# A change to a kernel

A Trainium2 kernel in Tile. Each change is traced through the code before it is run; then its result is given, and at the end why.

## The inputs

From the reference program:

~~~python
D_MODEL = 1024
BATCH = 1
SEQ = 512
DEPTH = 2
RMS_EPS = 1e-6
LN_EPS = 1e-5
MIX_WIDTH = D_MODEL
POOL_WIDTH = MIX_WIDTH // 2
POOL_WINDOWS = (2, 4, 8, 16)
POOL_GROUPS = len(POOL_WINDOWS)
POOL_GROUP_DIM = POOL_WIDTH // POOL_GROUPS
SSM_WIDTH = MIX_WIDTH - POOL_WIDTH
SSM_GROUP_DIM = 16
SSM_GROUPS = SSM_WIDTH // SSM_GROUP_DIM
SSM_STATE = 64
DT_MIN = 0.001
DT_MAX = 0.1
CONV_CHANNELS = D_MODEL
CONV_KERNEL = 31
N_EVEN = (DEPTH + 1) // 2
N_ODD = DEPTH // 2
HEAD_DIM = 64
D_FF = 2816
ROPE_THETA = 10000.0
NORM_EPS = 1e-6
NEG_INF = -1e30
A_HEADS = 4
A_VDIM = 2 * HEAD_DIM
A_OUT = A_HEADS * A_VDIM
A_QBLOCK = 128
A_SIZES = (2 * A_HEADS * HEAD_DIM, 2 * A_HEADS * HEAD_DIM, A_OUT)
A_COLS = sum(A_SIZES)
B_HEADS = 8
B_DIM = B_HEADS * HEAD_DIM
B_W_RANK = 64
B_A_RANK = 64
B_G_RANK = 128
B_GN_EPS = 64e-5
B_SIZES = (B_DIM, B_DIM, B_DIM, B_W_RANK, B_A_RANK, B_G_RANK)
B_COLS = sum(B_SIZES)
AB_COLS = A_COLS + B_COLS
C_HEADS = 8
C_KV_GROUPS = 2
CMP_BLOCK = 32
def setup_inputs(seed=0):
    out = dict(first_inputs(seed))
    for name, value in second_inputs(seed + 1).items():
        if name != "x":
            out[name + "_2"] = value
    return out
def setup_inputs(seed=0):
    import zlib
    import numpy as np
    out = dict(_drawn_inputs(seed))
    spreads = {}
    factors = {'ssm_a_re': 64.0,
     'conv_ln_b': 4.896,
     'ffa_norm_2': 4.165,
     'ffb_norm_2': 5.979,
     'diff_subln_2': 21.805,
     'rwkv_a0_2': 3.754,
     'rwkv_kk_2': 5.02,
     'rwkv_ka_2': 2.889,
     'rwkv_lnw_2': 33.538,
     'rwkv_lnb_2': 34.207,
     'nsa_pe_k_2': 64.0,
     'nsa_pe_v_2': 34.576,
     'mlstm_conv_b_2': 64.0,
     'mlstm_ig_b_2': 64.0,
     'mlstm_norm_2': 64.0,
     'final_norm_2': 7.474,
     'ssm_b_re': 2.973,
     'ssm_b_im': 2.998,
     'ssm_c_re': 2.967,
     'ssm_c_im': 2.964,
     'cd_w_in_2': 4.65,
     'cd_w_out_2': 3.624,
     'nsa_w1_k_2': 8.0,
     'nsa_w2_k_2': 8.0,
     'nsa_w1_v_2': 5.131,
     'nsa_w2_v_2': 3.847,
     'mlstm_conv_w_2': 8.0,
     'mlstm_fg_b_2': 8.0}
    for name, (base, spread) in spreads.items():
        noise = np.random.default_rng([zlib.crc32(name.encode()), seed]).standard_normal(out[name].shape)
        drawn = base * np.exp(spread * noise) if base else spread * noise
        out[name] = jnp.asarray(drawn.astype(out[name].dtype))
    for name, factor in factors.items():
        out[name] = (out[name] * factor).astype(out[name].dtype)
    return out
~~~

## The kernel

This version passes the check below. Parts that the changes do not touch are left out, as marked.

~~~python
import math
from contextlib import ExitStack
import numpy as np
import concourse.bass as bass
import concourse.tile as tile
from concourse import mybir
from concourse.masks import make_identity
F32 = mybir.dt.float32
F16 = mybir.dt.float16
AF = mybir.ActivationFunctionType
ALU = mybir.AluOpType
PSUM = bass.MemoryType.PSUM
DRAM = bass.MemoryType.DRAM
P = 128
T = 512
D = 1024
KD = D // P
FF = 2816
KF = FF // P
WS = 64.0
IWS = 1.0 / WS
FS = 16.0
# ... lines 23 to 29 stand in the diff
def _chunks(w, cols, c=P):
    k = w.shape[0] // P
    w = w[:, cols].reshape(k, P, -1, c)
    return np.ascontiguousarray(w.transpose(2, 1, 0, 3)).reshape(-1, P, k * c)
def _pv(v):
    return np.ascontiguousarray(v.reshape(-1, P).T)
def _cols(*spans):
    return np.concatenate([np.arange(a, b) for a, b in spans])
def _layout(inp):
# ... lines 39 to 79 left out
    A = 1536
# ... lines 81 to 116 left out
def _consts():
# ... lines 118 to 136 left out
    o["c_cnt"] = np.broadcast_to(np.stack([1.0 / np.minimum(pos, w) for w in WINDOWS])[None], (P, 4, 16))
    blk = (p[:, None] // 64) == (p[None, :] // 64)
    o["c_bo"] = blk.astype(np.float32)
    o["c_bo2"] = (p[:, None] // 64 == np.arange(2)[None, :]).astype(np.float32)
    r, t64 = p[:, None] % 64, np.arange(64)[None, :]
# ... lines 142 to 148 stand in the diff
        self.tc, self.nc, self.A, self.out = tc, tc.nc, A, out
        self.taps = taps or {}
        nc = self.nc
        pool = lambda *a, **k: ctx.enter_context(tc.tile_pool(*a, **k))
        self.cp = pool(name="cp", bufs=1)
        self.wst = pool(name="wst", bufs=3)
        self.wsp = pool(name="wsp", bufs=3)
        self.hp = pool(name="hp", bufs=2)
        self.nk = pool(name="nk", bufs=2)
        self.rb = self.inv = self.fn = None
        self.stream = ""
        self.dr = pool(name="dr", bufs=1, space=DRAM)
        cp = self.cp
# ... lines 162 to 165 left out
        self.ident = cp.tile([P, P], F32, name="ident")
# ... lines 167 to 173 left out
    def const(self, pool, name, shape):
        t = pool.tile(shape, F32, name=name)
        self.nc.scalar.dma_start(t, self.A[name])
        return t
# ... lines 178 to 183 left out
    def aux(self):
        n = "a" + self.stream
        return self.pp.tile([P, T], F32, name=n, bufs=self.banks[n])
# ... lines 187 to 189 left out
    def small(self, shape, name, bufs=2):
        return self.nk.tile(shape, F32, name=name + self.stream, bufs=bufs)
# ... lines 192 to 194 left out
    def wload(self, src):
# ... lines 196 to 199 left out
        wh = self.wsp.tile([P, 1024], F16, name="wh")
        nc.scalar.activation(wh[:, :n], st[:, :n], AF.Copy, scale=WS)
# ... lines 202 to 207 stand in the diff
    def form1(self, src, kn, xh, xl):
        wh, wl = self.wload(src)
        ps = self.mm()
        for k in range(kn):
            s = slice(k * P, (k + 1) * P)
            self.nc.tensor.matmul(ps, wh[:, s], xh[:, k], start=(k == 0), stop=False)
            self.nc.tensor.matmul(ps, wh[:, s], xl[:, k], start=False, stop=False)
            self.nc.tensor.matmul(ps, wl[:, s], xh[:, k], start=False, stop=(k == kn - 1))
        return ps
    def form2(self, src, kn, xh, xl, dst, c=P):
        wh, wl = self.wload(src)
        wh = wh[:, :kn * c].rearrange("p (k c) -> p k c", k=kn)
        wl = wl[:, :kn * c].rearrange("p (k c) -> p k c", k=kn)
        ps = self.mm()[:, :4 * c].rearrange("p (t c) -> p t c", t=4)
        for t in range(4):
            s = slice(t * P, (t + 1) * P)
            for k in range(kn):
                self.nc.tensor.matmul(ps[:, t], xh[:, k, s], wh[:, k], start=(k == 0), stop=False)
                self.nc.tensor.matmul(ps[:, t], xh[:, k, s], wl[:, k], start=False, stop=False)
                self.nc.tensor.matmul(ps[:, t], xl[:, k, s], wh[:, k], start=False, stop=(k == kn - 1))
        self.nc.vector.tensor_tensor(dst, ps, self.rhoc.unsqueeze(2).to_broadcast([P, 4, c]), op=ALU.mult)
# ... lines 229 to 231 left out
        ps = self.aux()
# ... lines 233 to 239 left out
    def rstd(self, s, n, eps):
        nc = self.nc
        ps = self.aux()
# ... lines 243 to 245 left out
        nc.vector.tensor_scalar(r, ps[:, :4], 1.0 / n, eps, op0=ALU.mult, op1=ALU.add)
        return self.rows(self.pow(r, -0.5), range(4))
    def moments(self):
        nc = self.nc
# ... lines 250 to 256 stand in the diff
        ps = self.aux()
        for j in range(4):
            t = slice(j * P, (j + 1) * P)
            nc.tensor.matmul(ps[:, j:j + 1], s[:, t], self.ones, start=True, stop=False)
            nc.tensor.matmul(ps[:, j:j + 1], q[:, t], self.ones, start=False, stop=True)
        v = self.cp.tile([P, 4], F32, name="nv", bufs=4)
        nc.vector.tensor_scalar(v, ps[:, :4], 1.0 / D, 1e-6, op0=ALU.mult, op1=ALU.add)
# ... lines 264 to 270 stand in the diff
        nc = self.nc
        V = nc.vector
        g = self.norms[:, i]
        if self.fn is not None:
# ... lines 275 to 284 stand in the diff
                V.scalar_tensor_tensor(h, self.x[:, m], g[:, m:m + 1], self.rb, op0=ALU.mult, op1=ALU.mult)
            self.split(hh[:, m], hl[:, m], h, V if m >= 6 else None)
        v = self.moments()
        r = self.pow(v, -0.5)
        t = self.cp.tile([P, 4], F32, name="rhoc", bufs=2)
# ... lines 290 to 293 left out
        if self.fn is not None:
            R = self.rows(r, range(4))
# ... lines 296 to 303 left out
        self.rb = self.spread(r, "rb")
        inv = self.cp.tile([P, 4], F32, name="inv", bufs=2)
        nc.gpsimd.tensor_tensor(inv, v, self.plus[:, :4], op=ALU.pow)
        self.inv = inv
        return hh, hl
    def norm_out(self, i, dst):
# ... lines 310 to 321 stand in the diff
        with ExitStack() as c:
            self.psum(c, mm=6, a=2)
            fp = c.enter_context(self.tc.tile_pool(name="fp", bufs=1))
            fw = c.enter_context(self.tc.tile_pool(name="fw", bufs=2))
            hh, hl = self.norm(ni)
            fh = fp.tile([P, KF, T], F16, name="fh")
# ... lines 328 to 361 left out
        V = self.nc.vector
# ... lines 363 to 366 left out
        V.tensor_scalar(k, k, 12582912.0, None, op0=ALU.subtract)
# ... lines 368 to 373 left out
        V.tensor_scalar(k, k, 127.0, 8388608.0, op0=ALU.add, op1=ALU.mult)
        V.tensor_copy(ki, k)
        V.scalar_tensor_tensor(out, p, 1.0, ki.bitcast(F32), op0=ALU.add, op1=ALU.mult)
    def s5_params(self, sp, tp):
        nc, A = self.nc, self.A
        V, G = nc.vector, nc.gpsimd
        S = {}
# ... lines 381 to 386 left out
        sm = lambda n, *s: sp.tile([P] + list(s or (16,)), F32, name=n)
# ... lines 388 to 399 left out
        V.tensor_scalar(k, k, 12582912.0, None, op0=ALU.subtract)
# ... lines 401 to 410 left out
        cs = S["cs"] = sm("cs", 7, 16)
# ... lines 412 to 433 left out
        kr, ki, k1, k2 = sm("kr"), sm("ki"), sm("k1"), sm("k2")
# ... lines 435 to 452 left out
    def s5_tables(self, S, q, qp, tp):
        nc = self.nc
        V, G = nc.vector, nc.gpsimd
        R = {}
        gs = slice(4 * q, 4 * q + 4)
        pr, pi, bb = S["pr"], S["pi"], S["bb"]
        R["a8"] = qp.tile([P, 4, 64], F32, name="a8")
# ... lines 460 to 476 left out
        V.tensor_tensor(CR, pw(pr), cb(0), op=ALU.mult)
        G.tensor_tensor(w[0], pw(pi), cb(1), op=ALU.mult)
        V.tensor_sub(CR, CR, w[0])
        V.tensor_tensor(CI, pw(pi), cb(0), op=ALU.mult)
        G.tensor_tensor(w[1], pw(pr), cb(1), op=ALU.mult)
        f = lambda t: t.rearrange("p g j h -> p (g j h)")
        V.scalar_tensor_tensor(f(CI), f(CI), -1.0, f(w[1]), op0=ALU.mult, op1=ALU.subtract)
        ps = self.aux()[:, :P]
# ... lines 485 to 489 left out
        kt = tp.tile([P, P], F32, name="kt")
# ... lines 491 to 493 left out
        Tm = R["T"] = qp.tile([P, 8, P], F32, name="Tm")
# ... lines 495 to 515 left out
    def s5_scan(self, R, q, ud, yd, qp, ek):
        nc = self.nc
        V, G = nc.vector, nc.gpsimd
# ... lines 519 to 526 left out
        ps = self.aux().rearrange("p (r a b) -> p r a b", r=2, a=4)
        for part in range(2):
            for g in range(4):
                for h in range(2):
                    hs = slice(h * 64, (h + 1) * 64)
# ... lines 532 to 536 left out
        V.tensor_tensor(u[0], xr, ct, op=ALU.mult)
        V.tensor_tensor(u[1], xi, st, op=ALU.mult)
        V.tensor_tensor(u[2], xi, ct, op=ALU.mult)
        V.tensor_tensor(u[3], xr, st, op=ALU.mult)
# ... lines 541 to 556 left out
            nc.tensor.matmul(ps[:, g // 2], R["T"][:, g], Ug[:, g], start=True, stop=False)
# ... lines 558 to 567 left out
    def even(self):
        nc, A = self.nc, self.A
        V, G = nc.vector, nc.gpsimd
        with ExitStack() as c:
            open_ = lambda n, b=1: c.enter_context(self.tc.tile_pool(name=n, bufs=b))
# ... lines 573 to 579 left out
            vec = self.const(sp, "ev_vec", [P, 2, 4])
            hh, hl = self.norm(0)
            S = self.s5_params(sp, tp)
# ... lines 583 to 585 left out
            cs = lambda t: t.rearrange("p (c s) -> p c s", s=8)
            for m in range(4):
                ps = self.form1(A["ev_in"][m], KD, hh, hl)
                V.tensor_mul(uS[:, m].rearrange("p s c -> p c s"), cs(ps), cs(self.rho))
                nc.sync.dma_start(ud[m].rearrange("g h s c -> (g h) s c"), uS[:, m])
            ys = []
            self.stream = "q"
            for q in range(4):
# ... lines 594 to 601 stand in the diff
                G.memset(u[:, 0:16], 0.0)
                self.scaled(u[:, 16:], ps)
# ... lines 604 to 619 left out
                V.scalar_tensor_tensor(z, pp, vec[:, 0, g:g + 1], z, op0=ALU.mult, op1=ALU.mult)
                self.split(yh[:, g], yl[:, g], z)
            zs = []
            for i in range(4):
                ps = self.form1(A["ev_in"][12 + i], KD, hh, hl)
                z = sp.tile([P, T], F32, name=f"zs{i}")
# ... lines 626 to 633 stand in the diff
                self.split(vh[:, m], vl[:, m], v, V)
            tc8 = lambda t: t.rearrange("p (t c) -> p c t", t=8)
            for i in range(4):
                pv = self.form1(A["glu"][2 * i], 4, vh, vl)
                pg = self.form1(A["glu"][2 * i + 1], 4, vh, vl)
# ... lines 639 to 646 left out
    def odd(self):
        nc, A = self.nc, self.A
        V, G = nc.vector, nc.gpsimd
        with ExitStack() as c:
            open_ = lambda n, b=1: c.enter_context(self.tc.tile_pool(name=n, bufs=b))
# ... lines 652 to 655 left out
            vec = self.const(sp, "od_vec", [P, 3, 8])
            mo = sp.tile([P, P], F32, name="mo")
            G.memset(mo, 1.0 / D)
            hh, hl = self.norm(1)
            V.tensor_scalar(taps, taps, 0.5, None, op0=ALU.mult)
            cs, zs = [None] * 8, [None] * 8
            gs = [sp.tile([P, 32 + T], F32, name=f"g{i}") for i in range(8)]
# ... lines 663 to 673 left out
            def conv(i, nv):
                cv = cs[i] = sp.tile([P, T], F32, name=f"cv{i}")
                bias = vec[:, 0, i:i + 1]
# ... lines 677 to 705 left out
            nc.scalar.activation(m0, mean, AF.Copy, scale=2.0)
            for i in range(8):
                late(i)
            dm = self.aux()
            s = self.nk.tile([P, T], F32, name="nsum", bufs=1)
# ... lines 711 to 728 stand in the diff
                nc.scalar.activation(t, cs[m], AF.Silu, bias=vec[:, 2, m:m + 1])
                V.tensor_mul(t, t, zs[m])
                self.split(yh[:, m], yl[:, m], t)
            self.stream = ""
            self.project_out("od_out", yh, yl)
    def rope(self, tk, dst, src, cs, tag="swap"):
        nc = self.nc
        sw = tk.tile([P, T], F32, name="swap", tag=tag)
        for j in range(4):
            nc.sync.dma_start(sw[j * 32:(j + 1) * 32], src[(j ^ 1) * 32:(j ^ 1) * 32 + 32])
        nc.gpsimd.tensor_mul(dst, src, cs[:, 0])
        nc.gpsimd.tensor_mul(sw, sw, cs[:, 1])
# ... lines 741 to 753 stand in the diff
        cols = slice(i * P, (i + 1) * P)
        hs = (slice(0, 64), slice(64, 128))
        tt = lambda name: tk.tile([P, T], F32, name=name)
# ... lines 757 to 766 stand in the diff
        V.tensor_scalar(ld, ld, cd, cd, op0=ALU.mult, op1=ALU.add)
        lc = tt("tb")
# ... lines 769 to 771 left out
        nc.scalar.activation(px, ld, AF.Exp)
        pi = tt("tc")
# ... lines 774 to 819 stand in the diff
                for j in range(4):
                    ch = 4 * e + j
                    nc.tensor.matmul(ps[:, j * P:(j + 1) * P], BK[hs[hb], ch // 2, (ch % 2) * P:(ch % 2) * P + P],
                                     KR[hs[hb], :, ch * 64:ch * 64 + 64], start=True, stop=True)
# ... lines 824 to 827 left out
        Lb = wk.tile([64, 16, 16], F32, name="Lb")
        bd = self.dr.tile([8, 8, 16, 16], F32, name=f"bd{i}")
        for kb in range(8):
            q, e, n = slice(16 * kb, 16 * kb + 16), kb // 4, 16 * (kb % 4)
            src = SL[q].rearrange("p h (a e) t -> p (h a) e t", e=2)[:, :, e, n:n + 16]
            (nc.sync if kb % 2 else nc.scalar).dma_start(bd[:, kb].rearrange("u s t -> s u t"), src)
# ... lines 834 to 849 stand in the diff
            w = tmp[:, :n * m].rearrange("p (a b) -> p a b", a=n)
            V.tensor_tensor(w, Lb[:, j, m:].unsqueeze(2).to_broadcast([64, n, m]),
                            xb[:, j, :m].unsqueeze(1).to_broadcast([64, n, m]), op=ALU.mult)
            V.tensor_tensor(xb[:, m:, :m], xb[:, m:, :m], w, op=ALU.subtract)
        V.tensor_copy(Xb[:, 1], xb.rearrange("p i c -> p c i"))
        xd = self.dr.tile([2, 8, 8, 16, 16], F32, name=f"xd{i}")
        for a in range(2):
            (nc.sync if a else nc.scalar).dma_start(xd[a].rearrange("u k r c -> (u k) (r c)"), Xb[:, a])
        for kb in range(8):
# ... lines 859 to 864 stand in the diff
            ps = c8(self.aux())
            for hb, pr, e, u in units:
                nc.tensor.matmul(ps[hs[e], u], SL[hs[e], hb, 2 * pr + e], X[hs[e], 0, u], start=True, stop=True)
            V.tensor_mul(Tt, ps, K["inv"][:, lv].unsqueeze(1).to_broadcast([P, 8, 64]))
            if lv == 0:
# ... lines 870 to 873 left out
            for hb, pr, e, u in units:
                nc.tensor.matmul(p2[hs[e], u], Tt[hs[e], u], X[hs[e], 1, u], start=True, stop=True)
            if lv == 0:
                V.tensor_sub(X[:, 0], X[:, 0], ps)
            V.tensor_sub(X[:, 1], X[:, 1], p2)
        ps = c8(self.aux())
# ... lines 880 to 899 stand in the diff
            pr, e, cc = ch // 2, ch % 2, slice(ch * 64, ch * 64 + 64)
            o = hs[e]
            un = Un[o, pr].rearrange("p h b -> p (h b)")
            if S is None:
                V.tensor_scalar(UV[o, ch], un, -1.0, None, op0=ALU.mult)
# ... lines 905 to 908 left out
            if ch < 7:
# ... lines 910 to 915 left out
                for b in hs:
                    if S is None:
                        V.tensor_scalar(n[b, b], ps[b, b], pcn[b, ch:ch + 1], None, op0=ALU.mult)
                    else:
                        V.scalar_tensor_tensor(n[b, b], ps[b, b], pcn[b, ch:ch + 1], d[b, b], op0=ALU.mult, op1=ALU.add)
            for hb, b in enumerate(hs):
                nc.tensor.matmul(py[b, cc], UV[:, ch, b], SA[:, hb, ch], start=(ch == 0), stop=False)
# ... lines 923 to 943 stand in the diff
            nc.tensor.matmul(ps[:, 2 * j:2 * j + 2], s[:, j * P:(j + 1) * P], bo2, start=True, stop=True)
# ... lines 945 to 951 stand in the diff
            nc.tensor.transpose(ps[:, j * P:(j + 1) * P], rb[:, 2 * j:2 * j + 2].rearrange("p a b -> p (a b)"), self.ident)
        return ps
    def diff_head(self, h, K, dk, yh, yl, q, k, vt):
        nc = self.nc
        V, G = nc.vector, nc.gpsimd
        o = dk.tile([P, 4, P], F32, name="do")
        ss = dk.tile([P, 4], F32, name="dss")
# ... lines 959 to 966 stand in the diff
                ps = self.aux()[:, :n]
                nc.tensor.matmul(ps, q[b, qt * P:(qt + 1) * P], k[b, :n], start=True, stop=True)
                pe.append(self.soft(dk, ps, mask, n, mx[:, cp:cp + 1], ls[:, cp:cp + 1], tag=f"pe{cp}"))
            V.reciprocal(ls, ls)
            V.tensor_mul(ls[:, 1:2], ls[:, 1:2], K["lamf"])
            G.tensor_scalar(pe[1][:, :n], pe[1][:, :n], ls[:, 1:2], None, op0=ALU.mult)
            V.scalar_tensor_tensor(pe[0][:, :n], pe[0][:, :n], ls[:, 0:1], pe[1][:, :n], op0=ALU.mult, op1=ALU.subtract)
            ps = self.aux()
            for kt in range(qt + 1):
# ... lines 976 to 986 stand in the diff
        V.tensor_mul(o, o, r.unsqueeze(2).to_broadcast([P, 4, P]))
# ... lines 988 to 994 stand in the diff
        nc, A = self.nc, self.A
        V, G = nc.vector, nc.gpsimd
        with ExitStack() as c:
            open_ = lambda n, b=1: c.enter_context(self.tc.tile_pool(name=n, bufs=b))
# ... lines 999 to 1001 left out
            tk = open_("m_t")
            wk = open_("m_w")
            dk = open_("m_d")
            K = {}
            K["vec"] = self.const(sp, "rk_vec", [P, 7, 4])
            mu = self.const(sp, "ab_mu", [P, 14])
            K["bo"] = self.const(sp, "c_bo", [P, P])
# ... lines 1009 to 1015 stand in the diff
            K["causal"] = self.const(sp, "c_causal", [P, T])
            cs = self.const(sp, "c_rope", [P, 2, T])
            sub = self.const(sp, "subln", [P, 1])
            lam = sp.tile([64, 4], F32, name="lam")
            nc.scalar.dma_start(lam, A["lam"])
# ... lines 1021 to 1023 left out
            hh, hl = self.norm(4)
            for n, j in (("w0h", 0), ("a0h", 1)):
                K[n] = sp.tile([P, 4], F32, name=n)
                V.tensor_scalar(K[n], K["vec"][:, j], 0.5, None, op0=ALU.mult)
# ... lines 1028 to 1037 left out
            le = sp.tile([P, 2], F32, name="le")
            nc.scalar.activation(le, ps[:, :2], AF.Exp)
            K["lamf"] = sp.tile([P, 1], F32, name="lamf")
# ... lines 1041 to 1056 stand in the diff
                    shifted(ps, n, t)
                    if n == 0:
                        nc.scalar.activation(K["wa"][0:64], t[0:64], AF.Tanh)
                        V.tensor_copy(K["wa"][64:128], t[64:128])
                    else:
                        nc.scalar.activation(K["gs"], t, AF.Tanh, scale=0.5)
# ... lines 1063 to 1092 stand in the diff
        V = nc.vector
        g32 = K["g32"]
        pi, pf = self.aux(), self.aux()
        for t in range(4):
            nc.tensor.transpose(pi[0:4, t * P:(t + 1) * P], g32[:, t, 24:28], self.ident)
# ... lines 1098 to 1103 left out
        nc.scalar.activation(e, e, AF.Exp, scale=-1.0)
        V.tensor_scalar(e, e, 1.0, None, op0=ALU.add)
        nc.scalar.activation(e, e, AF.Ln)
        V.scalar_tensor_tensor(x, x, 0.0, e, op0=ALU.min, op1=ALU.subtract)
        one = r4("gone", "raw")
        V.memset(one, 1.0)
        V.tensor_tensor_scan(b, one, x, 0.0, op0=ALU.mult, op1=ALU.add)
# ... lines 1111 to 1114 left out
        ps = self.aux()
# ... lines 1116 to 1122 left out
    def compress(self, s, K, sp, cw, zt):
        nc, A = self.nc, self.A
        V, G = nc.vector, nc.gpsimd
        zs = cw.tile([P, 2, T], F32, name="zst")
        for g in range(2):
            gs = slice(g * 64, g * 64 + 64)
# ... lines 1129 to 1138 left out
        ps = self.acc()
# ... lines 1140 to 1151 left out
        V.tensor_scalar(u, u, 0.044715, 1.0, op0=ALU.mult, op1=ALU.add)
        V.tensor_mul(u, u, x)
        nc.scalar.activation(u, u, AF.Tanh, scale=math.sqrt(2.0 / math.pi))
        hid = t("ch")
        V.scalar_tensor_tensor(hid, u, 1.0, x, op0=ALU.add, op1=ALU.mult)
        ps = self.aux()
        if s == "k":
# ... lines 1159 to 1163 left out
            cs = self.const(cw, "c_rope_c", [P, 2, 31])
# ... lines 1165 to 1181 left out
    def nsa_pair(self, i, K, nk, yh, yl, q):
        nc = self.nc
        V, G = nc.vector, nc.gpsimd
        g = i // 2
        o = nk.tile([P, 4, P], F32, name="no")
        for qt in range(4):
            n = (qt + 1) * P
            for hb in range(2):
# ... lines 1190 to 1192 left out
                mx = nk.tile([P, 3], F32, name="nmx", bufs=2)
                ls = nk.tile([P, 3], F32, name="nls", bufs=2)
                po = self.acc()
                for j in range(3):
                    ps = self.aux()
                    if j == 0:
                        m, mask, keys = 31, K["cmpm"][:, qt], K["kcmp"][b, g * 31:g * 31 + 31]
                    else:
                        m, mask = n, K["causal"][:, 384 - qt * P:512]
# ... lines 1202 to 1205 left out
                    at = nk.tile([P, 4, P], F32, name="nat")
# ... lines 1207 to 1228 left out
        ps = self.aux()
        for qt in range(4):
            nc.tensor.transpose(ps[:, qt * P:(qt + 1) * P], o[:, qt], self.ident)
        self.split(yh[:, i], yl[:, i], ps, V)
    def mlstm_head(self, h, K, ms, yh, yl):
        nc = self.nc
        V, G = nc.vector, nc.gpsimd
        b = slice((h % 2) * 64, (h % 2) * 64 + 64)
        q, k, tg, vt = K["qk"][h // 2], K["qk"][2 + h // 2], K["tg"], K["dv"]
# ... lines 1238 to 1270 left out
        for t in range(4):
            sq = ms.tile([P, P], F32, name="msq")
# ... lines 1273 to 1275 left out
        ps = self.aux()
# ... lines 1277 to 1281 left out
    def mix1(self):
        nc, A = self.nc, self.A
        V, G = nc.vector, nc.gpsimd
        with ExitStack() as c:
            open_ = lambda n, b=1: c.enter_context(self.tc.tile_pool(name=n, bufs=b))
# ... lines 1287 to 1290 left out
            nk = open_("x_n", 2)
# ... lines 1292 to 1295 left out
            K["valid"] = self.const(sp, "c_valid", [P, 1])
            self.rot = self.const(sp, "c_rot", [P, P])
            cs = self.const(sp, "c_rope", [P, 2, T])
            cwt = self.const(sp, "ml_cw", [P, 4, 4])
            K["mv"] = self.const(sp, "ml_vec", [P, 2, 4])
# ... lines 1301 to 1308 stand in the diff
                zt = nk.tile([P, T], F32, name="sm")
                self.scaled(zt, dense(4 + j))
                K[s + "cmp"] = self.compress(s, K, sp, cw, zt)
            for j, n in enumerate(("ks", "kw")):
                s = nk.tile([P, T], F32, name="sm")
# ... lines 1314 to 1334 left out
                s = nk.tile([P, T], F32, name="sm")
# ... lines 1336 to 1339 left out
            def qk(n):
                ps = dense(n)
                raw = ms.tile([P, 4 + T], F32, name="raw")
# ... lines 1343 to 1374 left out
    def run(self, segs=SEGS):
        for s in segs:
            if s == "fn":
                self.fn = 2
            elif s == "out":
                with ExitStack() as c:
                    self.psum(c, a=2)
                    self.norm_out(9, self.out)
            elif s.startswith("ff"):
                self.ffn(s[2:], {"a0": 3, "b0": 5, "a1": 6, "b1": 8}[s[2:]])
            else:
                getattr(self, s)()
def kernel(**inputs):
# ... lines 1388 to 1401 left out
    got = np.asarray(r.results[0]["out_0"])
    return np.ascontiguousarray(got.transpose(1, 0, 2).reshape(D, T).T)[None]
~~~

## The check

Each version is built for the chip and then run in the instruction-level simulator with its race detector on. The run must end, and the outputs must be finite and agree with the reference within bounds. A version can fail by a data race, a semaphore race, a deadlock, NaN or inf, wrong values, a read of memory that it has not written, or a refusal by the build. The simulator fills memory that was never written with NaN and refuses most reads of bytes that still belong to an earlier tile. Tile gives a tile its slot at its first write; tiles of one tag take their slots in the order in which the code first writes them, while other ready work may be reordered; a deadlock over slots is found when the kernel is built.

## Change 1, to the kernel above

~~~diff
--- before.py
+++ after.py
@@ -23,7 +23,8 @@
 NEG = -1e30
 WINDOWS = (2, 4, 8, 16)
 LAM_INIT = 0.8 - 0.6 * math.exp(0.0)
-AB_ORDER = (0, 1, 2, 3, 4, 14, 15, 5, 6, 7, 16, 17, 8, 9, 10, 18, 19, 11, 12, 13, 20, 21)
+AB_ORDER = (0, 1, 2, 3, 4, 14, 15, 5, 6, 7, 16, 17, 8, 9, 10, 18, 19, 11, 12, 20, 21, 13)
+HIGH = 0
 CONV = (31, 0, 31, 0, 31, 0, 31, 16)
 FIRST, LAST = (0, 1, 2, 4), (3, 6, 5, 7)
 SEGS = ("even", "odd", "fn", "ffa0", "mix0", "ffb0", "ffa1", "mix1", "ffb1", "out")
@@ -142,7 +143,6 @@
     o["c_rkm"] = np.concatenate([r < t64, r <= t64], 1)
     o["c_inv"] = np.concatenate([
         (r // (2 * w) == t64 // (2 * w)) & (r // w % 2 == 1) & (t64 // w % 2 == 0) for w in (16, 32)], 1)
-    o["c_eye"] = np.broadcast_to(np.eye(16).reshape(1, 256), (64, 256))
     return {k: np.ascontiguousarray(np.asarray(v, np.float32)) for k, v in o.items()}
 class Net:
     def __init__(self, ctx, tc, A, out, taps=None):
@@ -202,6 +202,8 @@
         wl = self.wsp.tile([P, 1024], F16, name="wl")
         nc.vector.scalar_tensor_tensor(wl[:, :n], st[:, :n], WS, wh[:, :n], op0=ALU.mult, op1=ALU.subtract)
         return wh, wl
+    def parts(self, name):
+        return self.hp.tile([P, KD, T // 2], F32, name=name).bitcast(F16)
     def split(self, hi, lo, src, eng=None):
         self.nc.scalar.activation(hi, src, AF.Copy)
         (eng or self.nc.gpsimd).tensor_sub(lo, src, hi)
@@ -250,7 +252,7 @@
         s = self.nk.tile([P, T], F32, name="nsum", bufs=1)
         nc.scalar.activation(s, self.x[:, 0], AF.Square)
         for m in range(1, KD):
-            q = self.nk.tile([P, T], F32, name="nsq")
+            q = self.nk.tile([P, T], F32, name="nsq", bufs=3)
             nc.scalar.activation(q, self.x[:, m], AF.Square)
             if m < KD - 1:
                 nc.vector.tensor_add(s, s, q)
@@ -264,7 +266,7 @@
         return v
     def spread(self, r, name):
         ps = self.rows(r, range(4))
-        t = self.cp.tile([P, T], F32, name=name, bufs=2)
+        t = self.cp.tile([P, T], F32, name=name)
         self.nc.scalar.activation(t, ps, AF.Copy)
         return t
     def norm(self, i):
@@ -275,10 +277,10 @@
             gg = self.cp.tile([P, KD], F32, name="gg")
             V.tensor_mul(gg, g, self.norms[:, self.fn])
             g = gg
-        hh = self.hp.tile([P, KD, T], F16, name="hh")
-        hl = self.hp.tile([P, KD, T], F16, name="hl")
+        hh = self.parts("hh")
+        hl = self.parts("hl")
         for m in range(KD):
-            h = self.nk.tile([P, T], F32, name="nh")
+            h = self.nk.tile([P, T], F32, name="nh", tag="nsq", bufs=3)
             if self.rb is None:
                 V.tensor_scalar(h, self.x[:, m], g[:, m:m + 1], None, op0=ALU.mult)
             else:
@@ -310,12 +312,12 @@
         nc = self.nc
         R = self.rows(self.pow(self.moments(), -0.5), range(4))
         for m in range(KD):
-            o = self.nk.tile([P, T], F32, name="nh")
+            o = self.nk.tile([P, T], F32, name="nh", tag="nsq", bufs=3)
             nc.vector.scalar_tensor_tensor(o, self.x[:, m], self.norms[:, i, m:m + 1], R, op0=ALU.mult, op1=ALU.mult)
             (nc.sync if m % 2 else nc.scalar).dma_start(dst[:, m], o)
-    def project_out(self, name, yh, yl):
+    def project_out(self, name, yh, yl, k0=0, k1=KD):
         for m in range(KD):
-            ps = self.form1(self.A[name][m], KD, yh, yl)
+            ps = self.form1(self.A[name][m, :, k0 * P:k1 * P], k1 - k0, yh[:, k0:k1], yl[:, k0:k1])
             self.nc.vector.scalar_tensor_tensor(self.x[:, m], ps, IWS, self.x[:, m], op0=ALU.mult, op1=ALU.add)
     def ffn(self, tag, ni):
         nc = self.nc
@@ -594,8 +596,8 @@
                 R = self.s5_tables(S, q, qp, tp)
                 ys.append(self.s5_scan(R, q, ud, yd, qp, ek))
             self.stream = ""
-            yh = self.hp.tile([P, KD, T], F16, name="hh")
-            yl = self.hp.tile([P, KD, T], F16, name="hl")
+            yh = self.parts("hh")
+            yl = self.parts("hl")
             for g in range(4):
                 ps = self.form1(A["ev_in"][4 + g], KD, hh, hl)
                 u = ek.tile([P, 16 + T], F32, name="up", bufs=1)
@@ -626,8 +628,8 @@
                 self.scaled(z, ps)
                 nc.scalar.activation(z, z, AF.Silu)
                 zs.append(z)
-            vh = self.hp.tile([P, KD, T], F16, name="hh")
-            vl = self.hp.tile([P, KD, T], F16, name="hl")
+            vh = self.parts("hh")
+            vl = self.parts("hl")
             for m in range(4):
                 v = ys[m].rearrange("p t c -> p (t c)")
                 V.scalar_tensor_tensor(v, uS[:, m].rearrange("p t c -> p (t c)"), vec[:, 1, m:m + 1], v, op0=ALU.mult, op1=ALU.add)
@@ -711,18 +713,18 @@
             for n, m in enumerate(FIRST + LAST):
                 V.tensor_sub(cs[m], cs[m], m0)
                 nc.tensor.matmul(dm, mo, cs[m], start=(n == 0), stop=(n == 7))
-                q = s if n == 0 else self.nk.tile([P, T], F32, name="nsq")
+                q = s if n == 0 else self.nk.tile([P, T], F32, name="nsq", bufs=3)
                 nc.scalar.activation(q, cs[m], AF.Square)
                 if n:
                     V.tensor_add(s, s, q)
-            q = self.nk.tile([P, T], F32, name="nsq")
+            q = self.nk.tile([P, T], F32, name="nsq", bufs=3)
             nc.scalar.activation(q, dm, AF.Square)
             V.scalar_tensor_tensor(s, q, -8.0, s, op0=ALU.mult, op1=ALU.add)
             for m in range(8):
                 V.tensor_sub(cs[m], cs[m], dm)
             R = self.rstd(s, D, 1e-5)
-            yh = self.hp.tile([P, KD, T], F16, name="hh")
-            yl = self.hp.tile([P, KD, T], F16, name="hl")
+            yh = self.parts("hh")
+            yl = self.parts("hl")
             for m in range(8):
                 V.scalar_tensor_tensor(cs[m], cs[m], vec[:, 1, m:m + 1], R, op0=ALU.mult, op1=ALU.mult)
                 t = ok.tile([P, T], F32, name="lt")
@@ -741,13 +743,12 @@
         nc.vector.tensor_add(dst, dst, sw)
     def soft(self, tk, ps, mask, n, mx, ls, tag="sp"):
         nc = self.nc
-        sm = tk.tile([P, T], F32, name="sm")
-        nc.vector.tensor_tensor_reduce(sm[:, :n], ps, mask, 1.0, -3e38, ALU.add, ALU.max, accum_out=mx)
+        pe = tk.tile([P, T], F32, name=tag, bufs=2)
+        nc.vector.tensor_tensor_reduce(pe[:, :n], ps, mask, 1.0, -3e38, ALU.add, ALU.max, accum_out=mx)
         nc.vector.tensor_scalar(mx, mx, -0.125, None, op0=ALU.mult)
-        pe = tk.tile([P, T], F32, name=tag)
-        nc.scalar.activation(pe[:, :n], sm[:, :n], AF.Exp, bias=mx, scale=0.125, accum_out=ls)
+        nc.scalar.activation(pe[:, :n], pe[:, :n], AF.Exp, bias=mx, scale=0.125, accum_out=ls)
         return pe
-    def rwkv_pair(self, i, K, sp, tk, wk, yh, yl, r, k, v):
+    def rwkv_prepare(self, i, K, sp, tk, wk, r, k, v):
         nc = self.nc
         V, G = nc.vector, nc.gpsimd
         vec = K["vec"]
@@ -757,10 +758,10 @@
         c4 = lambda t: t.rearrange("p (a b) -> p a b", a=4)
         c8 = lambda t: t.rearrange("p (a b) -> p a b", a=8)
         pairs = lambda t: t.rearrange("p (a e b) -> p a e b", a=4, e=2)
-        lora = wk.tile([P, 2, P], F32, name="lora", bufs=2)
-        nc.scalar.dma_start(lora, self.A["lora"][:, :, cols])
-        ps = self.aux()
-        nc.tensor.matmul(ps, lora[0:64, 0], K["wa"][0:64], start=True, stop=True)
+        lora = wk.tile([P, P], F32, name="lora")
+        nc.scalar.dma_start(lora, self.A["lora"][:, 0, cols])
+        ps = self.aux()
+        nc.tensor.matmul(ps, lora[0:64], K["wa"][0:64], start=True, stop=True)
         ld = tt("ta")
         nc.scalar.activation(ld, ps, AF.Tanh, scale=0.5, bias=K["w0h"][:, i:i + 1])
         cd = -0.5 * math.exp(-0.5)
@@ -774,46 +775,32 @@
         nc.scalar.activation(pi, lc, AF.Exp, scale=-1.0)
         pt = lc
         nc.scalar.activation(pt, lc, AF.Exp)
-        pcn = sp.tile([P, 8], F32, name="pcn", bufs=2)
+        pcn = sp.tile([P, 8], F32, name="pcn", bufs=3)
         V.tensor_copy(pcn, pt[:, 63::64])
         sq = tt("td")
         nc.scalar.activation(sq, k, AF.Square, scale=vec[:, 2, i:i + 1])
-        R = self.rstd2(sq, K["bo2"], 1.0, 1e-12)
+        rb = wk.tile([P, 8, 64], F32, name="nrb", tag="Tt")
+        R = self.rstd2(sq, K["bo2"], 1.0, 1e-12, rb)
         kk = tt("td")
         V.scalar_tensor_tensor(kk, k, vec[:, 2, i:i + 1], R, op0=ALU.mult, op1=ALU.mult)
-        KR = sp.tile([P, 2, T], F32, name="KR")
+        KR = K["buf"]("KR", i).rearrange("p (a b) -> p a b", a=2)
         V.tensor_mul(KR[:, 0], kk, px)
         G.tensor_mul(KR[:, 1], r, pt)
         ps = self.aux()
-        nc.tensor.matmul(ps, lora[64:128, 0], K["wa"][64:128], start=True, stop=True)
+        nc.tensor.matmul(ps, lora[64:128], K["wa"][64:128], start=True, stop=True)
         a = tt("ta")
         nc.scalar.activation(a, ps, AF.Tanh, scale=0.5, bias=K["a0h"][:, i:i + 1])
         V.tensor_scalar(a, a, 0.5, 0.5, op0=ALU.mult, op1=ALU.add)
         V.tensor_mul(kk, kk, a)
-        BK = sp.tile([P, 4, 256], F32, name="BK")
+        BK = K["buf"]("BK", i).rearrange("p (a b) -> p a b", a=4)
         for e in range(2):
             V.tensor_mul(BK[:, :, e * 192:e * 192 + 64], pairs(kk)[:, :, e], pairs(pi)[:, :, e])
         V.tensor_scalar(a, a, vec[:, 3, i:i + 1], K["ka1"][:, i:i + 1], op0=ALU.mult, op1=ALU.add)
         G.tensor_mul(k, k, a)
         V.tensor_mul(BK[:, :, 64:192], c4(k), c4(pi))
         V.scalar_tensor_tensor(r, r, vec[:, 4, i:i + 1], k, op0=ALU.mult, op1=ALU.mult)
-        ps = self.aux()
-        nc.tensor.matmul(ps, K["bo"], r, start=True, stop=True)
-        bv = sp.tile([P, T], F32, name="bv", bufs=2)
-        V.tensor_mul(bv, ps, v)
-        UV = sp.tile([P, 8, P], F32, name="UV")
-        ps = c4(self.aux())
-        for ch in range(8):
-            nc.tensor.matmul(ps[hs[1 - ch % 2], ch // 2], c8(v)[:, ch], self.ident, start=True, stop=True)
-        for e in range(2):
-            nc.scalar.activation(UV[hs[1 - e], e::2], ps[hs[1 - e]], AF.Copy)
-        tq = sp.tile([P, 4, P], F32, name="tq")
-        ps = self.aux()
-        for j in range(4):
-            nc.tensor.transpose(ps[:, j * P:(j + 1) * P], KR[:, 0, j * P:(j + 1) * P], self.ident)
-        nc.scalar.activation(tq, c4(ps), AF.Copy)
-        SL = sp.tile([P, 2, 8, 64], F32, name="SL")
-        SA = sp.tile([P, 2, 8, 64], F32, name="SA")
+        SL = K["buf"]("SL", i).rearrange("p (h c t) -> p h c t", h=2, c=8)
+        SA = K["buf"]("SA", i).rearrange("p (h c t) -> p h c t", h=2, c=8)
         for hb in range(2):
             for e in range(2):
                 ps = self.aux()
@@ -834,16 +821,10 @@
         nc.sync.dma_start(Lb, bd.rearrange("u k s t -> (u k) s t"))
         X = sp.tile([P, 2, 8, 64], F32, name="XY")
         G.memset(X, 0.0)
-        tb = sp.tile([P, 8, P], F32, name="tbk")
-        for e in range(2):
-            ps = self.aux()
-            for j in range(4):
-                nc.tensor.transpose(ps[:, j * P:(j + 1) * P],
-                                    BK[:, 2 * e + j // 2, (j % 2) * P:(j % 2) * P + P], self.ident)
-            nc.scalar.activation(tb[:, 4 * e:4 * e + 4], c4(ps), AF.Copy)
         Xb = wk.tile([64, 2, 16, 16], F32, name="Xb")
         xb = Xb[:, 0]
-        V.tensor_copy(xb, K["eye"])
+        G.memset(xb, 0.0)
+        G.memset(xb.rearrange("p a b -> p (a b)")[:, 0::17], 1.0)
         tmp = wk.tile([64, 64], F32, name="xtmp", bufs=2)
         for j in range(15):
             n, m = 15 - j, j + 1
@@ -859,6 +840,30 @@
             q, n = slice(16 * kb, 16 * kb + 16), 16 * (kb % 4)
             (nc.sync if kb % 2 else nc.scalar).dma_start(
                 X[q, :, :, n:n + 16].rearrange("p a u c -> p (a u) c"), xd[:, :, kb].rearrange("a u r c -> r (a u) c"))
+        ps = self.aux()
+        nc.tensor.matmul(ps, K["bo"], r, start=True, stop=True)
+        bv = sp.tile([P, T], F32, name="bv", bufs=2)
+        V.tensor_mul(bv, ps, v)
+        UV = K["buf"]("UV", i).rearrange("p (c t) -> p c t", c=8)
+        ps = c4(self.aux())
+        for ch in range(8):
+            nc.tensor.matmul(ps[hs[1 - ch % 2], ch // 2], c8(v)[:, ch], self.ident, start=True, stop=True)
+        for e in range(2):
+            nc.scalar.activation(UV[hs[1 - e], e::2], ps[hs[1 - e]], AF.Copy)
+        tb = K["buf"]("tb", i).rearrange("p (c t) -> p c t", c=8)
+        for e in range(2):
+            ps = self.aux()
+            for j in range(4):
+                nc.tensor.transpose(ps[:, j * P:(j + 1) * P],
+                                    BK[:, 2 * e + j // 2, (j % 2) * P:(j % 2) * P + P], self.ident)
+            nc.scalar.activation(tb[:, 4 * e:4 * e + 4], c4(ps), AF.Copy)
+        return dict(i=i, pcn=pcn, KR=KR, bv=bv, UV=UV, tb=tb, SL=SL, SA=SA, X=X)
+    def rwkv_solve(self, R, K, sp, wk):
+        nc = self.nc
+        V = nc.vector
+        hs = (slice(0, 64), slice(64, 128))
+        c8 = lambda t: t.rearrange("p (a b) -> p a b", a=8)
+        SL, X, KR, UV = (R[n] for n in ("SL", "X", "KR", "UV"))
         units = [(hb, pr, e, 4 * hb + pr) for hb in range(2) for pr in range(4) for e in range(2)]
         for lv in range(2):
             Tt = wk.tile([P, 8, 64], F32, name="Tt")
@@ -880,20 +885,35 @@
         for hb, pr, e, u in units:
             r_ = hs[1 - e]
             nc.tensor.matmul(ps[hs[e], u], SL[r_, hb, 2 * pr + e], UV[r_, 2 * pr + e, hs[hb]], start=True, stop=True)
-        lv = sp.tile([P, 8, 64], F32, name="lv", tag="BK")
+        lv = wk.tile([P, 8, 64], F32, name="lv", tag="Tt")
         nc.scalar.activation(lv, ps, AF.Copy)
         ps = c8(self.aux())
         for hb, pr, e, u in units:
             nc.tensor.matmul(ps[hs[e], u], X[hs[e], 1, u], lv[hs[e], u], start=True, stop=True)
         Un = sp.tile([P, 4, 2, 64], F32, name="Un")
         nc.scalar.activation(Un, ps.rearrange("p (h a) b -> p a h b", h=2), AF.Copy)
+        tq = sp.tile([P, 4, P], F32, name="tq")
+        ps = self.aux()
+        for j in range(4):
+            nc.tensor.transpose(ps[:, j * P:(j + 1) * P], KR[:, 0, j * P:(j + 1) * P], self.ident)
+        nc.scalar.activation(tq, ps.rearrange("p (a b) -> p a b", a=4), AF.Copy)
         WT = sp.tile([P, 4, 2, 64], F32, name="WT")
         pe = [c8(self.aux()) for _ in range(2)]
         for hb, pr, e, u in units:
             nc.tensor.matmul(pe[e][hs[hb], pr], tq[hs[e], pr, hs[hb]], X[hs[e], 1, u], start=True, stop=True)
         for e in range(2):
             nc.scalar.activation(WT[:, :, e], pe[e][:, 0:4], AF.Copy)
-        self.stream = "x"
+        R.update(Un=Un, WT=WT)
+    def rwkv_chain(self, R, K, sp, tk, wk, yh, yl):
+        nc = self.nc
+        V, G = nc.vector, nc.gpsimd
+        vec = K["vec"]
+        hs = (slice(0, 64), slice(64, 128))
+        tt = lambda name: tk.tile([P, T], F32, name=name)
+        i, pcn, KR, bv, UV, SA, tb, Un, WT = (
+            R[n] for n in ("i", "pcn", "KR", "bv", "UV", "SA", "tb", "Un", "WT"))
+        g2 = wk.tile([P, P], F32, name="g2")
+        nc.scalar.dma_start(g2, self.A["lora"][:, 1, i * P:(i + 1) * P])
         py = self.acc()
         S = None
         for ch in range(8):
@@ -923,21 +943,22 @@
             if S is not None:
                 nc.tensor.matmul(py[:, cc], S, KR[:, 1, cc], start=False, stop=(ch == 7))
             S = n
-        y = tt("pa")
+        y = sp.tile([P, T], F32, name="y", tag="tq")
         nc.scalar.activation(y, py, AF.Copy)
         ps = self.aux()
         nc.tensor.matmul(ps, K["bo"], y, start=True, stop=True)
         V.scalar_tensor_tensor(y, ps, -1.0 / 64, y, op0=ALU.mult, op1=ALU.add)
-        sq = tt("pb")
+        sq = self.nk.tile([P, T], F32, name="nsq", bufs=3)
         nc.scalar.activation(sq, y, AF.Square)
-        R = self.rstd2(sq, K["bo2"], 1.0 / 64, 64e-5)
+        rb = self.nk.tile([P, 8, 64], F32, name="nrb", tag="nsum", bufs=1)
+        R = self.rstd2(sq, K["bo2"], 1.0 / 64, 64e-5, rb)
         V.scalar_tensor_tensor(y, y, vec[:, 5, i:i + 1], R, op0=ALU.mult, op1=ALU.mult)
         V.scalar_tensor_tensor(y, y, vec[:, 6, i:i + 1], bv, op0=ALU.add, op1=ALU.add)
         ps = self.aux()
-        nc.tensor.matmul(ps, lora[:, 1], K["gs"], start=True, stop=True)
+        nc.tensor.matmul(ps, g2, K["gs"], start=True, stop=True)
         V.tensor_mul(y, y, ps)
         self.split(yh[:, 4 + i], yl[:, 4 + i], y, V)
-    def rstd2(self, s, bo2, scale, eps):
+    def rstd2(self, s, bo2, scale, eps, rb):
         nc = self.nc
         ps = self.aux()
         for j in range(4):
@@ -945,7 +966,6 @@
         r = self.small([P, 8], "nr")
         nc.vector.tensor_scalar(r, ps[:, :8], scale, eps, op0=ALU.mult, op1=ALU.add)
         r2 = self.pow(r, -0.5, 8)
-        rb = self.nk.tile([P, 8, 64], F32, name="nrb", tag="nsum", bufs=1)
         nc.scalar.activation(rb, r2.unsqueeze(2).to_broadcast([P, 8, 64]), AF.Copy)
         ps = self.aux()
         for j in range(4):
@@ -959,8 +979,8 @@
         for qt in range(4):
             n = (qt + 1) * P
             mask = K["causal"][:, 384 - qt * P:512]
-            mx = dk.tile([P, 2], F32, name="mx")
-            ls = dk.tile([P, 2], F32, name="ls")
+            mx = dk.tile([P, 2], F32, name="mx", bufs=2)
+            ls = dk.tile([P, 2], F32, name="ls", bufs=2)
             pe = []
             for cp in range(2):
                 b = slice(cp * 64, cp * 64 + 64)
@@ -976,11 +996,11 @@
                 nc.tensor.transpose(ps[:, kt * P:(kt + 1) * P], pe[0][:, kt * P:(kt + 1) * P], self.ident)
             at = dk.tile([P, 4, P], F32, name="at", bufs=2)
             nc.scalar.activation(at[:, :qt + 1], ps[:, :n].rearrange("p (a b) -> p a b", b=P), AF.Copy)
-            ps = self.aux()[:, :P]
+            ps = self.aux()
+            ps, sq = ps[:, :P], ps[:, P:2 * P]
             for kt in range(qt + 1):
-                nc.tensor.matmul(ps, at[:, kt], vt[:, kt, h * P:(h + 1) * P], start=(kt == 0), stop=(kt == qt))
+                nc.tensor.matmul(ps, at[:, kt], vt[:, kt], start=(kt == 0), stop=(kt == qt))
             V.tensor_copy(o[:, qt], ps)
-            sq = dk.tile([P, P], F32, name="dsq")
             nc.scalar.activation(sq, o[:, qt], AF.Square, accum_out=ss[:, qt:qt + 1])
         V.tensor_scalar(ss, ss, 1.0 / P, 1e-6, op0=ALU.mult, op1=ALU.add)
         r = self.pow(ss, -0.5)
@@ -988,7 +1008,7 @@
         ps = self.aux()
         for qt in range(4):
             nc.tensor.transpose(ps[:, qt * P:(qt + 1) * P], o[:, qt], self.ident)
-        y = dk.tile([P, T], F32, name="sm")
+        y = o.rearrange("p a b -> p (a b)")
         nc.scalar.activation(y, ps, AF.Copy, scale=K["sub"])
         self.split(yh[:, h], yl[:, h], y)
     def mix0(self):
@@ -1009,7 +1029,6 @@
             K["bo2"] = self.const(sp, "c_bo2", [P, 2])
             K["rkm"] = self.const(sp, "c_rkm", [P, P]).rearrange("p (w t) -> p w t", w=2)
             K["inv"] = self.const(sp, "c_inv", [P, P]).rearrange("p (l c) -> p l c", l=2)
-            K["eye"] = self.const(sp, "c_eye", [64, 256]).rearrange("p (a b) -> p a b", a=16)
             K["S"] = [sp.tile([P, P], F32, name=f"S{j}") for j in range(4)]
             for t in K["S"]:
                 G.memset(t, 0.0)
@@ -1041,16 +1060,28 @@
             V.scalar_tensor_tensor(K["lamf"], le[:, 0:1], LAM_INIT, le[:, 1:2], op0=ALU.add, op1=ALU.subtract)
             K["wa"] = sp.tile([P, T], F32, name="wa")
             K["gs"] = sp.tile([P, T], F32, name="gs")
-            yh = self.hp.tile([P, KD, T], F16, name="hh")
-            yl = self.hp.tile([P, KD, T], F16, name="hl")
-            vt = sp.tile([P, 4, T], F32, name="vt")
+            yh = self.parts("hh")
+            yl = self.parts("hl")
             got = {}
             def shifted(ps, n, dst):
-                raw = tk.tile([P, 1 + T], F32, name="raw")
+                raw = tk.tile([P, 1 + T], F32, name="raw", bufs=2)
                 G.memset(raw[:, 0:1], 0.0)
                 self.scaled(raw[:, 1:], ps)
                 G.tensor_sub(dst, raw[:, :T], raw[:, 1:])
                 V.scalar_tensor_tensor(dst, dst, mu[:, n:n + 1], raw[:, 1:], op0=ALU.mult, op1=ALU.add)
+            def pairs(i):
+                self.stream = "r"
+                R[i] = self.rwkv_prepare(i, K, sp, tk, wk, got[i, 0], got[i, 1], got[i, 2])
+                for n in ((), (0,), (1,), (2, 3))[i]:
+                    self.stream = "r"
+                    self.rwkv_solve(R[n], K, sp, wk)
+                    self.stream = "x"
+                    self.rwkv_chain(R[n], K, sp, tk, wk, yh, yl)
+                    if n == 1:
+                        for m in range(KD):
+                            nc.sync.dma_start(self.x[:, m], xd[:, m])
+                self.stream = "d"
+            R = {}
             def take(n, ps):
                 if n < 2:
                     t = tk.tile([P, T], F32, name="ta")
@@ -1063,30 +1094,44 @@
                         V.tensor_scalar(K["gs"], K["gs"], 0.5, 0.5, op0=ALU.mult, op1=ALU.add)
                 elif n < 14:
                     i, j = divmod(n - 2, 3)
-                    d = tk.tile([P, T], F32, name="rkv"[j] + "t", bufs=1)
+                    d = tk.tile([P, T], F32, name="rkv"[j] + "t", bufs=2)
                     shifted(ps, n, d)
                     got[i, j] = d
                     if j == 2:
-                        self.stream = "r"
-                        self.rwkv_pair(i, K, sp, tk, wk, yh, yl, got[i, 0], got[i, 1], got[i, 2])
-                        self.stream = "d"
+                        with self.tc.high_priority(HIGH):
+                            pairs(i)
                 else:
                     h, j = divmod(n - 14, 2)
-                    s = dk.tile([P, T], F32, name="sm")
+                    s = tk.tile([P, 1 + T], F32, name="raw", bufs=2)[:, :T]
                     self.scaled(s, ps)
-                    d = dk.tile([P, T], F32, name="qr" if j == 0 else "kr")
-                    self.rope(dk, d, s, cs, "pe1")
+                    d = dk.tile([P, T], F32, name="qr" if j == 0 else "kr", bufs=2)
+                    self.rope(dk, d, s, cs)
                     got["qk"[j]] = d
                     if j == 1:
-                        self.diff_head(h, K, dk, yh, yl, got["q"], got["k"], vt)
-            def run(a, b):
-                for n in range(a, b):
-                    take(AB_ORDER[n], self.form1(A["ab_in"][n], KD, hh, hl))
-            run(0, 5)
-            for i in range(4):
-                self.form2(A["ab_v"][i], KD, hh, hl, vt[:, :, i * P:(i + 1) * P])
-            run(5, 22)
-            self.project_out("ab_out", yh, yl)
+                        self.diff_head(h, K, dk, yh, yl, got["q"], got["k"], got["v"])
+            xd = self.dr.tile([P, KD, T], F32, name="xd_")
+            for m in range(KD):
+                nc.scalar.dma_start(xd[:, m], self.x[:, m])
+            names = ("KR", "SA", "UV", "tb")
+            flat = lambda t: t.rearrange("p a b -> p (a b)")
+            own = {n: sp.tile([P, 1024], F32, name=n) for n in names + ("KR2", "BK", "SL", "SL1")}
+            lent = {}
+            for j, n in enumerate(names):
+                lent[n, 1] = flat(self.x[:, 2 * j:2 * j + 2])
+                lent[n, 3] = flat((hh, hl)[j // 2][:, 4 * (j % 2):4 * (j % 2) + 4]).bitcast(F32)
+            lent["KR", 2], lent["SL", 1], lent["SL", 3] = own["KR2"], own["SL1"], own["SL1"]
+            K["buf"] = lambda n, i: lent.get((n, i), own[n])
+            for j, n in enumerate(AB_ORDER):
+                if n < 14:
+                    take(n, self.form1(A["ab_in"][j], KD, hh, hl))
+                else:
+                    i = (n - 14) // 2
+                    if n % 2:
+                        got["v"] = dk.tile([P, 4, P], F32, name="vt", bufs=2)
+                        self.form2(A["ab_v"][i], KD, hh, hl, got["v"])
+                    take(n, self.form1(A["ab_in"][j], KD, hh, hl))
+            self.project_out("ab_out", yh, yl, 0, 4)
+            self.project_out("ab_out", yh, yl, 4, 8)
             self.stream = ""
     def mlstm_gates(self, K, sp, ms):
         nc = self.nc
@@ -1301,8 +1346,8 @@
             K["gb"] = self.const(sp, "ml_gb", [4, 2])
             self.stream = "n"
             hh, hl = self.norm(7)
-            yh = self.hp.tile([P, KD, T], F16, name="hh")
-            yl = self.hp.tile([P, KD, T], F16, name="hl")
+            yh = self.parts("hh")
+            yl = self.parts("hl")
             K["qk"], K["og"] = [], []
             dense = lambda n: self.form1(A["cd_in"][n], KD, hh, hl)
             for j, s in enumerate("kv"):
~~~

### Trace

**Step 1. The hunks in order.**
- `AB_ORDER` moves 13 to the end; `HIGH = 0` is new.
- `c_eye` goes.
- `parts` allocates F32 `[P, 8, 256]` viewed as F16 `[P, 8, 512]`.
- `nsq` has 3 slots and takes over `nh`. `rb` and the other `spread` tiles drop to one slot.
- `project_out` takes a range of k.
- `soft` works in place in `pe`, two slots.
- `rwkv_pair` splits into prepare, solve and chain. KR, BK, SL, SA, UV and tb come from `K["buf"]`.
- `lora` splits into `lora` and `g2`; `rb` is passed into `rstd2`; `lv` moves to tag `Tt`, `y` to tag `tq`.
- `diff_head`: `sq` goes to PSUM, `y` overlays `o`, `vt` is per head.
- `mix0`: x is saved to DRAM and lent, hh/hl are lent, and pairs are pipelined.

**Step 2. Order and weights.** Old code: `take(AB_ORDER[n], self.form1(A["ab_in"][n], ...))`. New code enumerates `j, n` and uses `A["ab_in"][j]` with `take(n, ...)`: the same pairing. The packing in `_layout` is left out. Positions 0, 1 give w/a and g; 2, 3, 4 give pair 0; 14, 15 head 0; and 20, 21 precede 13. Pair 3 (n=11, 12, 13) triggers at the last entry. Every head's q, v, k is formed before it.

**Step 3. parts and views.** 256 F32 is 512 F16, so shapes hold. `hh[:, 0:4]` flat is 2048 F16, or 1024 F32, 4096 bytes at an offset of 0 or 4096: aligned. The four lent pieces are hh low, hh high, hl low, hl high, all disjoint.

**Step 4. Does pair 3 overwrite hh while it is still needed?** KR for i=3 is written inside `pairs(3)`, which `take(13, form1(...))` calls after that form1 has been traced. It is the last reader of hh and hl. `yh` and `yl` are the other slots of the tags. The WAR edges are on the same tile, and Tile makes them.

**Step 5. x as scratch.** `nc.scalar.dma_start(xd[:, m], self.x[:, m])` runs for all 8 m after `norm(4)`. Pair 1 writes x[:, 0:2], 2:4, 4:6, 6:8 as KR, SA, UV, tb, each 1024 F32. Restoration follows `rwkv_chain(R[1])`, in `pairs(2)`. The next reader of x is `project_out`. No printed line between them reads x. `xd` and `R` are bound in mix0 before `pairs` is first called, and prepare's own `xd` is a local with DRAM names `xd0`..`xd3`, distinct from `xd_`.

**Step 6. Buffer lifetimes, trip by trip.**
- i=0: own KR, SA, UV, tb, SL are filled; no solve.
- i=1: x pieces and SL1 are filled; then solve and chain 0 read the own set.
- i=2: KR2 and own SA, UV, tb, SL are refilled, after chain 0 in the code. Then solve and chain 1.
- i=3: hh/hl and SL1 (solve 1 is past); then 2 and 3.

BK is used only inside prepare, including the `tb` transposes at its end; columns 0:64, 64:192, 192:256 are all written. `pcn` has 3 slots. `bv` has 2: bv2 needs chain 0, bv3 needs chain 1, both earlier.

**Step 7. XY has one slot in sp if the pool opens at one: a deadlock?** The line opening `sp` is left out. Take one slot. `G.memset(X, 0.0)` of pair 1 precedes solve 0, which still reads X0. It must wait for the WT matmuls of solve 0. Does solve 0 need anything behind that memset? Its aux tiles follow prepare 1's last ones in the tag: those for bv, UV (two users) and tb. Their inputs are r, v and BK, none from X1, so they drain. Tag `Tt`: prepare 1's rb is written before X and released by the transposes. Un, tq and WT are first taken by solve. Xb1 is released by its copies to DRAM `xd1`, not by X1. Solve 0 can therefore run while X1 waits, since other ready work may be reordered. i=2 repeats this with X1/X2; i=3 with X2/X3, and solve 3 follows chain 2. No cycle.

**Step 8. tq and Tt.** Order is tq0, y0, tq1, y1, and so on. y0 waits for the WT matmuls of solve 0, which precede it; tq3 waits for y2's last split. Both are 2048 bytes. In chain, `rb` under `nsum` is read only by the four transposes of `rstd2`, after which R lives in PSUM.

**Step 9. Identity without c_eye.** `xb` is `[64, 16, 16]`; flattened to 256, `[:, 0::17]` is 0, 17, ..., 255: 16 elements, the diagonal. The preceding memset fills the rest. Both are GpSimd writes to SBUF on the same partitions, ordered by the WAW edge.

**Step 10. soft and diff_head.** The reduce has one PSUM and one SBUF input; the PSUM page of the Trainium skill allows VectorE one PSUM tensor. Exp in place is elementwise. `sq` is F32 in PSUM from ScalarE, a 4-byte write, which the same page allows. Could it collide in the bank with `V.tensor_copy(o[:, qt], ps)`? The Square reads `o[:, qt]`, so it waits for that copy, which waits for the matmuls. Nothing reads `sq`. The write `y` into `o` reads ps, which needs all four transposes of o; the WAR edge is the same set. `vt[:, kt]` is `[P, P]`, and form2's dst is `[P, 4, P]`.

**Step 11. take and rope.** `raw` is `[P, 513]`, `s` its first 512, fully written by `scaled`. Swap now has its own tag. A third rt waits for prepare 0, which is earlier.

**Step 12. project_out.** Half the columns gives n=512; form1 with kn=4 already serves `glu`. Both halves add into x, scaled by IWS. yh 0..3 come from heads, 4..7 from chains, so all are written.

**Step 13. norm.** h under `nsq` is released by its split. `self.rb` is last read in the loop over m, before the `spread` that replaces it; one slot suffices. `inv` is unaffected.

**Step 14. Names and space.** chain defines `i, pcn, KR, bv, UV, SA, tb, Un, WT, tt, hs`; the lines left out in the chain and solve loops could use others, but none is seen. `high_priority(HIGH)` is a builder call whose definition is not shown. Space changes in KiB: KR2 and SL1 +8, old vt -8 and new +4, rkv +6, raw +2, pe/swap +6, qr/kr +4, sm -2, pa/pb -4, nsq/nh -2, rb/rho about -4, small pieces about -2.5. That is growth of some 7.5 in mix0. The total cannot be formed, because pools and constants are left out; this is the main open risk.

**Step 15. Weighing.** No fault was found on the printed lines. The riskiest new access is the lending of x and hh. It is closed by the copy to `xd` before pair 1, the restoring loop under `if n == 1`, and 13 standing last in `AB_ORDER`. The one-slot X closes because the aux users after it need nothing from X. The forecast is a pass, with lack of SBUF space, then a slot deadlock, as the remaining doubts.

Verdict before the run: it passes the check (chance of passing: 75 in 100).

### Result

The version passed the check.

## Why change 1 passed

A near version produced NaN or inf:

~~~text
NonfiniteError: hh_6502 has 980 nan elements, 1.495361328125%
~~~

From that version to this one:

~~~diff
--- before.py
+++ after.py
@@ -24,5 +24,5 @@
 WINDOWS = (2, 4, 8, 16)
 LAM_INIT = 0.8 - 0.6 * math.exp(0.0)
-AB_ORDER = (0, 1, 2, 3, 4, 14, 15, 5, 6, 7, 16, 17, 8, 9, 10, 18, 19, 11, 12, 13, 20, 21)
+AB_ORDER = (0, 1, 2, 3, 4, 14, 15, 5, 6, 7, 16, 17, 8, 9, 10, 18, 19, 11, 12, 20, 21, 13)
 HIGH = 0
 CONV = (31, 0, 31, 0, 31, 0, 31, 16)
~~~

The change lends `hh` and `hl` to pair 3 as F32 scratch: `lent[n, 3] = flat((hh, hl)[j // 2]...).bitcast(F32)` makes `hh` hold KR and SA, and `hl` hold UV and tb. This is sound only if no projection still needs the normalised input. The new end of `AB_ORDER`, `..., 11, 12, 20, 21, 13)`, ensures that. `take(13, ...)` is what calls `pairs(3)`, and its argument `form1` has already been traced, as have the `form1` calls for 20 and 21 and the `form2` for head 3's `vt`. Those reads therefore precede the overwrites, and Tile orders each write after them.

The near version ended `11, 12, 13, 20, 21`. Pair 3 then wrote its scratch into `hh` before head 3 read `hh` as F16. Tile keeps that code order faithfully, so the reads got F32 words cut into F16 halves. The message fits: 980 of 65536 elements, one `[128, 512]` slice of `hh`, is 1.4954%. If about half of the halves are arbitrary low bits, and 1 in 32 of those has an all-ones exponent, some 1.56% would be NaN (an estimate). The read is likely in the `form1` for 20, the first after the overwrite. The deciding rule, that the last read of a buffer borrowed without a save and restore must come first in the code, follows from the code.

The trace in hindsight. Step 4 decided it: it asked whether pair 3 overwrites `hh` too early and closed the question with the `form1` of 13 as the last reader. Step 2 supplied the order, "20, 21 precede 13", and step 15 named 13 standing last among the closing lines, which is what the near run confirms. 

Step 7 rested on an assumed slot count, since the line that opens `sp` is left out. Step 14 left the space total and `high_priority` open. The pass settles, for the build and simulator, that the kernel fits, that no slot deadlock arises and that the builder accepts the call. A run on a chip is not run.

To carry over. When a change lends a live input buffer to a later stage as scratch without saving and restoring it, list every remaining reader of that buffer in code order and check that the borrowing stage comes after the last. Tile's ordering keeps a wrongly placed overwrite in place rather than catching it.
